# A change to a kernel

A Trainium2 kernel in raw Bass. Each change is traced through the code before it is run; then its result is given, and at the end why.

## The inputs

From the reference program:

~~~python
D_MODEL = 1024
BATCH = 1
SEQ = 128
DEPTH = 2
DEC_BATCH = 1
DEC_SEQ = 512
PAST_LEN = 128
GRID_W = 64
HEAD_DIM = 64
H_A = 4
H_B = 8
H_C = 8
KV_C = 2
NA_KH = 8
NA_KW = 16
ROPE_THETA = 10000.0
N_EXPERTS = 16
N_GROUPS = 4
EXPERTS_PER_GROUP = N_EXPERTS // N_GROUPS
TOP_K = 2
D_EXPERT = 256
Q_BLOCK = 128
N_BRANCH = 3
BRANCH_W = H_B * HEAD_DIM
LN_EPS = 1e-5
RMS_EPS = 1e-6
IN_SPLITS = (2 * H_A * HEAD_DIM, 2 * H_A * HEAD_DIM, H_A * 2 * HEAD_DIM,
             H_B * HEAD_DIM, H_B * HEAD_DIM, H_B * HEAD_DIM,
             H_C * HEAD_DIM, KV_C * HEAD_DIM, KV_C * HEAD_DIM)
V_PIECES = (2, 5, 8)
kernel_name = 'hybrid_diffusion_parallel_mixer_step'
~~~

The reference program's inputs, by name, type and shape:

~~~text
x_prompt: float32 [1, 128, 1024]
x_sample: float32 [1, 512, 1024]
c: float32 [1, 1024]
cache_a_k: float32 [1, 2, 128, 2, 4, 64]
cache_a_v: float32 [1, 2, 128, 4, 128]
cache_b_k: float32 [1, 2, 128, 8, 64]
cache_b_v: float32 [1, 2, 128, 8, 64]
cache_c_k: float32 [1, 2, 128, 2, 64]
cache_c_v: float32 [1, 2, 128, 2, 64]
c_ctx: float32 [1024]
w_mod: float32 [2, 1024, 6144]
b_mod: float32 [2, 6144]
w_in: float32 [2, 1024, 3840]
w_gate: float32 [2, 1024, 3072]
b_gate: float32 [2, 3072]
lam: float32 [2, 4, 64]
a_subln: float32 [2, 128]
rpb: float32 [2, 8, 15, 31]
c_qnorm: float32 [2, 64]
c_knorm: float32 [2, 64]
w_br: float32 [2, 3, 512, 1024]
w_o: float32 [2, 1024, 1024]
ln_g: float32 [2, 2, 1024]
ln_b: float32 [2, 2, 1024]
w_router: float32 [1024, 16]
router_bias: float32 [16]
moe_w1: float32 [2, 16, 1024, 256]
moe_w3: float32 [2, 16, 1024, 256]
moe_w2: float32 [2, 16, 256, 1024]
~~~

## The kernel

This version passes the check below. Parts that the changes do not touch are left out, as marked.

~~~python
import math
import numpy as np
import concourse.bass as bass
from concourse import mybir
from contextlib import ExitStack
D = 1024
KB = D // 128
DEPTH = 2
LAT = 4
NT = LAT + 1
CTX = LAT
TOK = NT * 128
LTOK = LAT * 128
HD = 64
NE = 16
# ... lines 16 to 21 left out
STRIPS = 4
# ... lines 23 to 42 left out
    for br in range(3):
# ... lines 44 to 52 left out
EXTRA = (2 * TOK - 1) // 128
# ... lines 54 to 60 left out
    for br in range(3):
# ... lines 62 to 119 left out
def build_kernel(nc, A, OUT):
    f32, bf16, u32, i32 = mybir.dt.float32, mybir.dt.bfloat16, mybir.dt.uint32, mybir.dt.int32
    ALU, ACT, AX = mybir.AluOpType, mybir.ActivationFunctionType, mybir.AxisListType
    ctx = ExitStack()
    def sb(name, shape):
        return ctx.enter_context(nc.sbuf_tensor(name, shape, f32))
    sems = []
    def sem(name):
        s = ctx.enter_context(nc.semaphore(name))
        sems.append(s)
        return s
    with ctx:
        ring = sb("ring", [128, SLOTS, PIECE])
        hT = sb("hT", [128, KB, TOK])
        zT = sb("zT", [128, KB, TOK])
        ident = sb("ident", [128, 128])
        sel = sb("sel", [128, 2 * STRIPS])
        cosT = sb("cosT", [128, LAT, HD])
        sinT = sb("sinT", [128, LAT, HD])
        mask = sb("mask", [128, LAT, 3 * GW])
        cs = sb("cs", [128, KB, 32])
        half = sb("half", [128, 16])
# ... lines 142 to 152 stand in the diff
        ones = ctx.enter_context(nc.sbuf_tensor("ones", [128, 128], bf16))
        tokid = ctx.enter_context(nc.sbuf_tensor("tokid", [128, NT, 2], bf16))
        selbf = ctx.enter_context(nc.sbuf_tensor("selbf", [128, NT, NE], bf16))
        iota1 = sb("iota1", [128, 128])
        ebase = sb("ebase", [128, 2, NE])
# ... lines 158 to 160 left out
        small_i = sb("small_i", [128, 2])
        nmax = sb("nmax", [128, 16])
        rsum = sb("rsum", [128, 16])
        rinv = sb("rinv", [128, 32])
        cmax, csum, cinv = sb("cmax", [128, 8]), sb("csum", [128, 8]), sb("cinv", [128, 8])
        cratio = sb("cratio", [128, 4])
        ratio = sb("ratio", [128, 2])
        small = sb("small", [128, 64])
        R = sb("R", [128, 27136])
        def area(start, size):
            return R[:, start:start + size]
# ... lines 172 to 191 left out
        lnst = area(26112, 16 * NT).rearrange("p (t a) -> p t a", t=NT)
        x = area(18944, 5120).rearrange("p (t n) -> p t n", t=NT)
        rows = area(0, 8192).rearrange("p (a n) -> p a n", a=8)
        G1 = area(8192, 2048).rearrange("p (v n) -> p v n", v=2)
        yg = area(10240, 512)
        h2 = area(13824, 2048).rearrange("p (s n) -> p s n", s=2)
        SH = area(15872, 2048).rearrange("p (v n) -> p v n", v=2)
        SC = area(24064, 2048).rearrange("p (v n) -> p v n", v=2)
        route = area(11264, 20 * NT * NE).rearrange("p (a t e) -> p a t e", a=20, t=NT)
# ... lines 201 to 206 stand in the diff
        xgT = zf[:, 3072:5120].rearrange("p (s k t) -> p s k t", s=2, k=KB)
        ysb = area(0, 2048).rearrange("p (s n) -> p s n", s=2)
# ... lines 209 to 213 left out
        in_ctx = area(2816 + NB * NE + 32, 2 * NB).rearrange("p (v b) -> p v b", v=2)
        gsel = [area(4096, 1024), area(17920, 1024)]
        Y2 = area(8704, 5120).rearrange("p (t n) -> p t n", t=NT)
        ps = ctx.enter_context(nc.psum_tensor("ps", [128, 8, 512], f32))
        rowsF = area(24064, 2048).rearrange("p (a n) -> p a n", a=2)
        def flat(bank, n):
            return ps[:, bank:bank + 2, :].rearrange("p b n -> p (b n)")[:, 0:n]
        sg = [zT[:], SG, SG]
        score_all = ps[:, 0:4, :].rearrange("p b n -> p (b n)")
        pair_score = score_all[:, 0:1792].rearrange("p (a n) -> p a n", a=2)[:, :, 0:640]
# ... lines 224 to 235 left out
        x_in, rows_in = sem("x_loaded"), sem("rows_loaded")
        x_out, new_k_out, new_v_out = sem("x_stored"), sem("new_k_stored"), sem("new_v_stored")
# ... lines 238 to 244 stand in the diff
        pe_first = sem("first_keys_scored")
        pe_score, pe_pt, pe_pv = sem("scores_ready"), sem("probs_transposed"), sem("values_mixed")
        pe_at = sem("diff_out_transposed")
        pe_gate, pe_br, pe_y = sem("gate_ready"), sem("branch_ready"), sem("y_ready")
        pe_rt, pe_h, pe_e = sem("router_ready"), sem("hidden_ready"), sem("expert_ready")
        v_chain = sem("dve_chain")
        a_mod, a_hT, a_copy, a_qk = sem("mod_rows_kept"), sem("hT_ready"), sem("unit_copied"), sem("qk_kept")
        a_exp, a_pt, a_oT, a_sg = sem("exp_ready"), sem("probsT_kept"), sem("diff_oT_kept"), sem("sigmoid_ready")
        a_rt, a_esg = sem("router_sigmoid"), sem("expert_sigmoid")
        mrow_out = sem("mod_rows_stored")
# ... lines 255 to 261 left out
        v_h2, v_rt, v_hot, v_idx, v_nmr = sem("h2_ready"), sem("chosen_ready"), sem("slot_onehot_ready"), sem("slot_tokens_ready"), sem("mean_ready")
# ... lines 263 to 265 left out
        v_sq, v_z, v_G, v_ln = sem("squares_summed"), sem("z_ready"), sem("gate_rows_kept"), sem("x_normed")
# ... lines 267 to 282 left out
            def step(self, ins, s, wait=True):
                ins.then_inc(s, 1)
                self.n[s.num] = self.n.get(s.num, 0) + 1
                if wait:
                    self.eng.wait_ge(s, self.n[s.num])
# ... lines 288 to 312 left out
        for br in range(3):
# ... lines 314 to 350 left out
        def further_ranks(ch, j):
            emask, rk = route[:, 12, 0, :], route[:, 13, :, 0]
            col = slice(j, j + 1) if isinstance(j, int) else j
# ... lines 354 to 371 left out
        def mod_turn(out):
            for b in range(4):
                last = nc.tensor.matmul(out[:, 8 * b:8 * b + 8], modraw[:, 128 * b:128 * b + 128], sel[:], start=True, stop=True)
            return last
        def mod_columns(ch, src):
            cols = modcol[:].rearrange("p (j b) v -> p j b v", b=4)
            biased = bmod[:, 0:16].rearrange("p (j b) -> p j b", b=4).unsqueeze(3).to_broadcast([128, STRIPS, 4, 2])
            ch.step(nc.vector.tensor_tensor(cols, src.rearrange("p (b j v) -> p j b v", b=4, v=2), biased, ALU.add), v_chain)
            shift, scale = modcol[:, 0:KB, :], modcol[:, KB:2 * KB, :]
            ch.step(nc.vector.tensor_scalar(scale, scale, 1.0, None, ALU.add), v_chain)
            term = small[:, 40:56].rearrange("p (k v) -> p k v", v=2)
            gain, offset = (lncol[:, a, :].unsqueeze(2).to_broadcast([128, KB, 2]) for a in range(2))
            ch.step(nc.vector.tensor_tensor(term, scale, offset, ALU.mult), v_chain)
            ch.step(nc.vector.tensor_tensor(shift, shift, term, ALU.add), v_chain)
            ch.step(nc.vector.tensor_tensor(scale, scale, gain, ALU.mult), v_mod)
# ... lines 387 to 420 left out
        for layer in range(DEPTH):
            pieces, n_pieces = STREAM[layer], len(STREAM[layer])
            last_layer = layer + 1 == DEPTH
            tail_slots = [slot_of(layer, i) for i in range(n_pieces - 3, n_pieces)]
            with nc.Block() as block:
                @block.sync
                def _(sp):
                    if layer == 0:
                        sp.dma_start(cs[:], A["cs"]).then_inc(cs_in, 16)
                        sp.dma_start(sel[:], A["sel"]).then_inc(sel_in, 16)
# ... lines 431 to 435 left out
                    def load(i, lay, at):
                        s = slot_of(layer, i)
                        sp.dma_start(ring[:, s, :], A["wall"][lay, at]).then_inc(full[s], 16)
# ... lines 439 to 450 left out
                    if last_layer:
                        sp.dma_start(rowsF[:], A["last_rows"]).then_inc(last_rows_in, 16)
# ... lines 453 to 461 left out
                def _(pool):
                    ch = Chain(pool)
                    if layer == 0:
                        ch.step(nc.gpsimd.memset(half[:], -0.5), g_half)
                        pool.wait_ge(pe_mod, 1)
                        pool.dma_start(zf[:, 0:256 + 2 * NT], A["counting"]).then_inc(count_in, 16)
                        for n, t in names:
                            pool.dma_start(t[:], A[n]).then_inc(consts_in, 16)
# ... lines 470 to 474 left out
                    def load_bias(b):
                        pool.dma_start(WB[:], A["bias"][layer, 2 * b:2 * b + 2].rearrange("s p r u -> p s r u")).then_inc(bias_in, 16)
# ... lines 477 to 486 left out
                    for br in range(3):
# ... lines 488 to 490 left out
                        elif layer:
                            for t in range(NT):
                                pool.wait_ge(a_n, t + 1)
                            pool.dma_start(A["x_state"].rearrange("t p n -> p t n"), x[:]).then_inc(x_out, 16)
                        pool.dma_start(KT[:, 0:ns, 640:768], A["cache_kT"][layer, br][:, 0:ns, :]).then_inc(cache_k_in, 16)
                        pool.dma_start(V[:, 5, 0:vw], A["cache_v"][layer, br][:, 0:vw]).then_inc(cache_v_in, 16)
# ... lines 497 to 505 left out
                        for c in CHUNKS[br]:
# ... lines 507 to 529 left out
                            if typ in ("v", "kv"):
                                pool.wait_ge(a_copy, AU.index(i) + 1)
                                pool.dma_start(OUT[("av", "bv", "cv")[br]][layer], V[:, CTX, 0:vw]).then_inc(new_v_out, 16)
# ... lines 533 to 544 left out
                    pool.dma_start(rows[:], A["rows"][layer]).then_inc(rows_in, 16)
                    pool.wait_ge(mrow_out, 16 * 2 * STRIPS)
                    def spread(dst, q, s):
                        for v in range(2):
                            pool.dma_start(dst[:, v, :], A["mrows"][v, q].partition_broadcast(128)).then_inc(s, 16)
# ... lines 550 to 552 left out
                    if not last_layer:
                        pool.wait_ge(v_z, 3 * KB)
                        pool.dma_start(par[:], A["par"][layer + 1]).then_inc(next_par_in, 16)
# ... lines 556 to 558 left out
                    def gather(e, s):
                        pool.indirect_dma_start(out=xg[:, s, :], out_offset=None, in_=A["h_rows"],
                                                in_offset=bass.IndirectOffsetOnAxis(ap=idx[:, e:e + 1], axis=0)).then_inc(xg_in[s], 16)
                    pool.wait_ge(h_out[0], 16 * ((NT + 1) // 2))
                    pool.wait_ge(h_out[1], 16 * (NT // 2))
                    def gather_weights(e):
                        if e >= 3:
                            pool.wait_ge(v_y, e - 2)
                        pool.indirect_dma_start(out=slot_w[:, e, :], out_offset=None, in_=A["comb"],
                                                in_offset=bass.IndirectOffsetOnAxis(ap=idx[:, e:e + 1], axis=0)).then_inc(wg_in[e % 3], 16)
                    for e in range(NB):
# ... lines 570 to 573 left out
                        if e == 2:
                            pool.wait_ge(v_h2, NT)
# ... lines 576 to 599 left out
                def _(pe):
# ... lines 601 to 612 left out
                    def mm(out, w, m, start, stop, frees=True, **kw):
                        ins = nc.tensor.matmul(out, w, m, start=start, stop=stop, **kw)
                        if frees and owed[0]:
                            owed[0] -= 1
                            ins.then_inc(freed, 1)
                        return ins
                    n_mod = [0]
                    def mod_piece(k, bank):
                        if k == 0 and n_mod[0]:
                            pe.wait_ge(a_mod, n_mod[0])
                        w = take("mod")
                        last = mod_strips(k, bank, w, mm)
                        if k == KB - 1:
                            last.then_inc(pe_mod, 1)
                            n_mod[0] += 1
                        used(1)
                    def sum_partials(g):
                        pe.wait_ge(v_freed, KB * g)
                        if n_mod[0]:
                            pe.wait_ge(a_mod, n_mod[0])
# ... lines 633 to 653 left out
                    if layer == 0:
# ... lines 655 to 663 left out
                        pe.wait_ge(a_mod, 1)
                        mod_turn(ps[:, 7, :]).then_inc(pe_ext, 1)
# ... lines 666 to 724 left out
                    def fill(br, n):
                        for _ in range(n):
                            h, k = divmod(filled[0] - 16 * KB * br, KB)
                            m, part = divmod(h, 2)
                            if k == 0:
                                if h < 2:
                                    if n_mod[0]:
                                        pe.wait_ge(a_mod, n_mod[0])
# ... lines 733 to 887 left out
                                used(1)
                    for br in range(3):
# ... lines 890 to 911 stand in the diff
                            if i >= 4:
                                pe.wait_ge(v_ln, i - 3)
                            for k in range(KB):
                                if i == 0:
                                    pe.wait_ge(v_z, 2 * KB + k + 1)
                                w = take("o", (2 * n if t < NT - 1 else 0) + k // 4).rearrange("p (k n) -> p k n", k=4)[:, k % 4, :]
                                last = mm(ps[:, out_bank(i), :], zT[:, k, 128 * t:128 * t + 128], w, k == 0, k == KB - 1, frees=k < KB - 1)
# ... lines 919 to 943 stand in the diff
                                         start=d == 1, stop=False, skip_group_check=True)
                    nc.tensor.matmul(ps[:, 4, 0:NT * NE], lt[:], selbf[:].rearrange("p t e -> p (t e)"), start=False, stop=True, skip_group_check=True)
# ... lines 946 to 955 left out
                    def transpose_tokens(e):
# ... lines 957 to 959 left out
                        for k in range(KB):
                            last = nc.tensor.transpose(ps[:, 2 + k // 4, 128 * (k % 4):128 * (k % 4) + 128],
                                                       xg[:, e % 3, 128 * k:128 * k + 128], ident[:])
                        last.then_inc(pe_xg, 1)
                    def hidden(e, j, w):
                        w = w.rearrange("p (k n) -> p k n", k=8)
                        for m in range(2):
                            for k in range(KB):
                                last = mm(ps[:, e % 2, 128 * (2 * j + m):128 * (2 * j + m) + 128], w[:, k, 128 * m:128 * m + 128],
                                          xgT[:, e % 2, k, :], k == 0, k == KB - 1, frees=k < KB - 1)
                        return last
                    def expert_out(e, w):
# ... lines 972 to 975 left out
                        for n in range(2):
                            for m in range(2):
                                last = mm(ps[:, 4 + n, :], he[:, e % 2, m, :], w[:, m, 512 * n:512 * n + 512], m == 0, m == 1, frees=False)
# ... lines 979 to 984 stand in the diff
                        if e >= 2:
# ... lines 986 to 1003 left out
                def _(act):
# ... lines 1005 to 1008 left out
                    n_mod = [0]
                    def keep_mod(bank):
                        act.wait_ge(pe_mod, n_mod[0] + 1)
                        if layer == 0 and n_mod[0]:
                            act.wait_ge(pe_ext, 1)
                        if n_stored[0]:
                            act.wait_ge(mrow_out, 16 * STRIPS * n_stored[0])
# ... lines 1016 to 1018 left out
                    def store_mod(g):
                        for j in range(STRIPS):
                            q, half_row = divmod(STRIPS * (g - 1) + j, 2)
                            act.dma_start(A["mrows"][:, q, 512 * half_row:512 * half_row + 512], modraw[32 * j:32 * j + 2, :]).then_inc(mrow_out, 16)
# ... lines 1023 to 1036 left out
                    if layer == 0:
                        act.dma_start(ident[:], A["ident"]).then_inc(ident_in, 16)
                        for t in range(NT):
                            act.dma_start(x[:, t, :], A["x"][t]).then_inc(xt_in[t], 16)
                        act.dma_start(par[:], A["par"][0]).then_inc(par_in, 16)
# ... lines 1042 to 1123 left out
                    def gates(br, hs):
                        for h in hs:
# ... lines 1126 to 1133 left out
                            ch.step(nc.scalar.activation(sg[br][:, m, 320 * part:320 * part + 320], ps[:, 6 + part, 0:320], ACT.Tanh,
                                                         scale=0.5, bias=bgate[:, 8 * br + m:8 * br + m + 1]), a_sg)
# ... lines 1136 to 1160 left out
                    def keep_out(u):
# ... lines 1162 to 1164 left out
                        ch.step(nc.scalar.copy(dst, src.rearrange("p (b t) -> p b t", b=4) if u == 0 else src), a_oT)
                    def attend(br):
# ... lines 1167 to 1175 left out
                                keep_out(unit_done(s - 3))
                        if br == 0:
# ... lines 1178 to 1200 stand in the diff
                        act.wait_ge(pe_xg, e + 1)
                        if e >= 2:
                            act.wait_ge(pe_h, e - 1)
                        ch.step(nc.scalar.copy(xgT[:, e % 2].rearrange("p k t -> p (k t)"), flat(2, 1024)), a_xg)
                    def store_output(e):
                        act.wait_ge(v_y, e + 1)
                        act.dma_start(A["y_rows"][e], ysb[:, e % 2, :]).then_inc(y_out[e % 2], 16)
                    keep_tokens(0)
                    act.wait_ge(v_w, 1)
                    act.dma_start(A["comb"].rearrange("(t p) e -> p t e", p=128), route[:, 7]).then_inc(w_out, 16)
# ... lines 1211 to 1223 left out
                def _(dve):
                    ch = Chain(dve)
                    V_ = nc.vector
                    def lambdas():
# ... lines 1228 to 1230 left out
                        ch.step(V_.reduce_sum(small[:, 0:2], lp, axis=AX.X), v_lam)
# ... lines 1232 to 1236 left out
                    def negated_mean(t):
                        dve.wait_ge(g_rs, t + 1)
                        ch.step(V_.tensor_scalar(lnst[:, t, 14:15], lnst[:, t, 12:13], lnst[:, t, 15:16], -1.0, ALU.mult, ALU.mult), v_nmr)
                    def modulate_half(t):
                        v = int(t == CTX)
                        dve.wait_ge(pe_xT, 2 * t + 2)
# ... lines 1243 to 1248 stand in the diff
                        for v in range(2):
                            ch.step(V_.memset(unit_col[:, v, v:v + 1], 1.0), v_chain)
                        ch.step(V_.tensor_scalar(cexp, cexp, 1.0, None, ALU.add), v_cs)
                        ch.step(V_.reciprocal(cexp, cexp), v_cs)
                        ch.step(V_.tensor_tensor(cs[:], cs[:], cexp, ALU.mult), v_cs)
                        dve.wait_ge(par_in, 16)
                        dve.wait_ge(pe_ext, 1)
                        mod_columns(ch, ps[:, 7, 0:32])
                        dve.wait_ge(a_raw, LAT)
                        for k in range(KB):
                            ch.step(V_.tensor_scalar(hT[:, k, 0:512], hT[:, k, 0:512], modcol[:, KB + k, 0:1], modcol[:, k, 0:1], ALU.mult, ALU.add), v_hT)
# ... lines 1260 to 1302 left out
                    def unit(i):
# ... lines 1304 to 1325 left out
                        else:
                            both = tok[:, q % 2, 0:256].rearrange("p (h a d) -> p h a d", h=2, a=2)
# ... lines 1328 to 1442 left out
                    def norm_output(u):
# ... lines 1444 to 1448 left out
                        ch.step(V_.tensor_tensor(tok[:, u % 2, :].rearrange("p (h d) -> p h d", h=4), a,
                                                 subln.unsqueeze(1).to_broadcast([128, 4, 128]), ALU.mult), v_anorm)
# ... lines 1451 to 1462 left out
                                norm_output(done)
                    for br in range(3):
# ... lines 1465 to 1470 stand in the diff
                            g = sg[br][:, m, :]
                            if br == 0:
# ... lines 1473 to 1478 left out
                    for v in range(2):
                        ch.step(V_.tensor_tensor(G1[:, v, :], G1[:, v, :], rows[:, 0, :], ALU.add), v_G)
                    if layer:
                        for k in (3, 4):
                            ch.step(V_.tensor_scalar(rows[:, k, :], rows[:, k, :], ALPHA, None, ALU.mult), v_G)
                    def second_modulation():
                        dve.wait_ge(g_in, 16 * 4)
                        for v in range(2):
                            ch.step(V_.tensor_tensor(SH[:, v, :], SH[:, v, :], rows[:, 1, :], ALU.add), v_G)
                            ch.step(V_.scalar_tensor_tensor(SC[:, v, :], SC[:, v, :], 1.0, rows[:, 2, :], ALU.add, ALU.add), v_G)
# ... lines 1489 to 1494 stand in the diff
                        v = int(t == CTX)
                        dve.wait_ge(xt_in[t], 16 if layer else 32)
                        if layer:
                            ch.step(V_.tensor_tensor(x[:, t, :], x[:, t, :], rows[:, 3, :], ALU.mult), v_chain)
                            ch.step(V_.tensor_tensor(x[:, t, :], x[:, t, :], rows[:, 4, :], ALU.add), v_chain)
                        for n in range(2):
# ... lines 1501 to 1504 left out
                            if layer:
                                ch.step(V_.tensor_tensor(x[:, t, cols], x[:, t, cols], yg, ALU.add), v_ln)
                            else:
                                ch.step(V_.scalar_tensor_tensor(x[:, t, cols], x[:, t, cols], ALPHA, yg, ALU.mult, ALU.add), v_ln)
                            half_stats(ch, t, n)
# ... lines 1510 to 1519 stand in the diff
                    def tiny(k):
                        return route[:, 18 + k // 4, :, 4 * (k % 4):4 * (k % 4) + 4]
                    def op2(dst, a, b, op):
                        ch.step(V_.tensor_tensor(dst, a, b, op), v_chain)
# ... lines 1524 to 1531 stand in the diff
                    T = [tiny(k) for k in range(8)]
# ... lines 1533 to 1536 left out
                    op2(T[4], more2[:, :, :, 0], more2[:, :, :, 1], ALU.add)
                    op2(T[5], both2[:, :, :, 0], both2[:, :, :, 1], ALU.max)
                    op2(T[4], T[4], T[5], ALU.max)
                    def first_best(dst, v, idx, n, tmp, top):
                        ch.step(V_.reduce_max(top, v, axis=AX.X), v_chain)
                        op2(tmp, v, wide(top, n), ALU.is_equal)
                        op2(tmp, tmp, idx.unsqueeze(1).to_broadcast([128, NT, n]), ALU.mult)
                        ch.step(V_.reduce_max(top, tmp, axis=AX.X), v_chain)
                        op2(dst, tmp, wide(top, n), ALU.is_equal)
                    top = T[7][:, :, 0:1]
                    first_best(T[0], T[4], eidx[:, NE - 4:NE], 4, T[1], top)
# ... lines 1548 to 1553 left out
                    both, w_, rank1, rk1, er = (plane(k) for k in (6, 7, 8, 9, 11))
# ... lines 1555 to 1604 left out
                    for k in range(2):
# ... lines 1606 to 1610 left out
                        op2(t1, t0, code.unsqueeze(1).to_broadcast([128, EXTRA, 64]), ALU.mult)
                        ch.step(V_.reduce_sum(ovf[:, k, 0:EXTRA].unsqueeze(2), t1, axis=AX.X), v_chain)
# ... lines 1613 to 1618 left out
                    op2(er, rank1, ebase[:, 0, :].unsqueeze(1).to_broadcast([128, NT, NE]), ALU.add)
                    ch.step(V_.tensor_scalar(rank1, rank1, 128.0, None, ALU.is_gt), v_chain)
                    op2(rank1, rank1, delta.unsqueeze(1).to_broadcast([128, NT, NE]), ALU.mult)
                    op2(er, er, rank1, ALU.add)
                    for k, hot1 in enumerate((one, two)):
                        op2(val, er, hot1, ALU.mult)
                        ch.step(V_.reduce_sum(T[0][:, :, 0:1], val, axis=AX.X), v_chain)
                        ch.step(V_.tensor_copy(yrow[:, k, :], T[0][:, :, 0]), v_yrow)
                    if not last_layer:
                        dve.wait_ge(next_par_in, 16)
                        dve.wait_ge(pe_ext, 1 + (layer == 0))
                        mod_columns(ch, ps[:, 4, 384:416])
                    def keep_output(e):
                        dve.wait_ge(wg_in[e % 3], 16 * (e // 3 + 1))
                        if e == NE:
                            extra_weight(ch)
                        dve.wait_ge(a_gsel, e + 1)
# ... lines 1636 to 1667 left out
            with nc.If(n_extra > 1):
                with nc.Fori(1, n_extra) as j:
                    with nc.Block() as block:
                        @block.sync
                        def _(sp):
                            first = sp.value_load(ovi[0:1, bass.ds(j, 1)], min_val=0, max_val=3 * (NE - 1))
                            for n, s in enumerate(tail_slots):
                                sp.dma_start(ring[:, s, :], A["wall"][layer, first + (MOE0 + n)]).then_inc(full[s], 16)
# ... lines 1676 to 1678 left out
                        def _(pool):
                            pool.wait_ge(v_idx, 1)
                            pool.indirect_dma_start(out=xg[:, 0, :], out_offset=None, in_=A["h_rows"],
                                                    in_offset=bass.IndirectOffsetOnAxis(ap=idx[:, NE:NE + 1], axis=0)).then_inc(xg_in[0], 16)
                            pool.indirect_dma_start(out=slot_w[:, NE, :], out_offset=None, in_=A["comb"],
                                                    in_offset=bass.IndirectOffsetOnAxis(ap=idx[:, NE:NE + 1], axis=0)).then_inc(wg_in[0], 16)
# ... lines 1685 to 1715 left out
                        def _(act):
                            act.wait_ge(pe_xg, 1)
                            nc.scalar.copy(xgT[:, 0].rearrange("p k t -> p (k t)"), flat(2, 1024)).then_inc(a_xg, 1)
                            act.wait_ge(pe_h, 1)
                            nc.scalar.activation(sig.rearrange("p m t -> p (m t)"), ps[:, 0, 0:256], ACT.Tanh, scale=0.5).then_inc(a_esg, 1)
                            act.wait_ge(v_G, 1)
                            nc.scalar.activation(gsel[NE % 2], G2[:, 0, :], ACT.Copy, scale=in_ctx[:, 1, NE:NE + 1]).then_inc(a_gsel, 1)
                            act.wait_ge(v_y, 1)
                            act.dma_start(A["y_rows"][NE + j], ysb[:, 0, :]).then_inc(extra_out, 16)
# ... lines 1725 to 1805 left out
    return (np.ascontiguousarray(a.transpose(1, 0, 2).astype(np.float32)) for a in (c, s))
# ... lines 1807 to 1820 left out
def lay_out(i):
    f = np.float32
    L = DEPTH
# ... lines 1824 to 1853 left out
    for l in range(L):
        for n, p in enumerate(WALL):
            if p[0] == "mod":
                wall[l, n] = i["w_mod"][l][128 * p[2]:128 * p[2] + 128, 2048 * p[1]:2048 * p[1] + 2048]
            elif p[0] == "in":
                if p[1] < 7:
                    w = i["w_in"][l][512 * p[2]:512 * p[2] + 512, 512 * p[1]:512 * p[1] + 512]
                    if p[1] < 2:
                        w = w.reshape(512, 2, 4, HD).transpose(0, 2, 1, 3).reshape(512, 512)
# ... lines 1863 to 1874 left out
            elif p[0] == "w3":
                wall[l, n] = kparts(i["moe_w3"][l, p[1]], 0, DE)
# ... lines 1877 to 1883 stand in the diff
    par[:, :, 200:264] = i["c_qnorm"][:, None, :]
    par[:, :, 264:328] = i["c_knorm"][:, None, :]
    par[:, :, 328:584] = i["lam"].reshape(L, 1, 256)
    for l in range(L):
        init = 0.8 - 0.6 * math.exp(-0.3 * l)
        par[l, :, 584], par[l, :, 585] = init, 1.0 - init
    a["par"] = par
    rows = np.empty((L, 8, D), f)
    for l in range(L):
        for n, q in enumerate((2, 3, 4)):
            rows[l, n] = i["b_mod"][l, D * q:D * q + D]
        gain, offset = (i["ln_g"][l - 1, 1], i["ln_b"][l - 1, 1]) if l else (np.ones(D, f), np.zeros(D, f))
        rows[l, 3], rows[l, 4] = gain, offset
        rows[l, 5], rows[l, 6] = i["ln_g"][l, 0], i["ln_b"][l, 0]
# ... lines 1898 to 1903 stand in the diff
    cv = np.zeros((L, 3, 128, 512), f)
    ka = i["cache_a_k"][0]
# ... lines 1906 to 1914 left out
    cv[:, 0] = i["cache_a_v"][0].reshape(L, 128, 512)
    cv[:, 1] = i["cache_b_v"][0].reshape(L, 128, 512)
    cv[:, 2, :, 0:128] = i["cache_c_v"][0].reshape(L, 128, 128)
    a["cache_kT"], a["cache_v"] = ck, cv
    pad = np.full((L, 8, 15, 3 * GW + GW + 15), FAR, f)
# ... lines 1920 to 1926 left out
def kernel(**inputs):
# ... lines 1928 to 1932 left out
    A = {k[3:]: nc.dram_tensor(k, v.shape, f32, kind="ExternalInput").ap() for k, v in arrays.items()}
    A["x_state"] = nc.dram_tensor("x_state", (NT, 128, D), f32, kind="Internal").ap()
    A["h_rows"] = nc.dram_tensor("h_rows", (TOK, D), f32, kind="Internal").ap()
    A["y_rows"] = nc.dram_tensor("y_rows", (NE + EXTRA, 128, D), f32, kind="Internal").ap()
    A["comb"] = nc.dram_tensor("comb", (TOK, NE), f32, kind="Internal").ap()
    A["mrows"] = nc.dram_tensor("mrows", (2, 4, D), f32, kind="Internal").ap()
# ... lines 1939 to 1950 left out
~~~

## The check

Each version is built for the chip and then run in the instruction-level simulator with its race detector on. The run must end, and the outputs must be finite and agree with the reference within bounds. A version can fail by a data race, a semaphore race, a deadlock, NaN or inf, wrong values, a read of memory that it has not written, or a refusal by the build. The simulator fills memory that was never written with NaN and refuses most reads of bytes that still belong to an earlier tile.

## Change 1, to the kernel above

~~~diff
--- before.py
+++ after.py
@@ -142,11 +142,12 @@
         wr = sb("wr", [128, KB, NE])
         rbias = sb("rbias", [128, NE])
         eidx = sb("eidx", [128, NE])
-        par = sb("par", [128, 48 + 24 + 128 + 64 + 64 + 256 + 2 + 2 * KB])
+        par = sb("par", [128, 48 + 24 + 128 + 64 + 64 + 256 + 2 + 4 * KB])
         bmod, bgate = par[:, 0:48], par[:, 48:72]
         subln, qnw, knw = par[:, 72:200], par[:, 200:264], par[:, 264:328]
         lam, laminit = par[:, 328:584], par[:, 584:586]
         lncol = par[:, 586:602].rearrange("p (a k) -> p a k", a=2)
+        own_lncol = par[:, 602:618].rearrange("p (a k) -> p a k", a=2)
         nlam = sb("nlam", [128, 1])
         modcol = sb("modcol", [128, 16, 2])
         lt = ctx.enter_context(nc.sbuf_tensor("lt", [128, 128], bf16))
@@ -201,6 +202,14 @@
         ovf = area(12864, 2 * (EXTRA + 1)).rearrange("p (a j) -> p a j", a=2)
         ovq = area(12960, 6 * 64).rearrange("p (a c) -> p a c", a=6)
         ovt = area(8192, 2 * EXTRA * 64).rearrange("p (a j c) -> p a j c", a=2, j=EXTRA)
+        cols2 = area(17920, 32).rearrange("p (v q k) -> p v q k", v=2, q=2)
+        wr_gain = area(17952, 256).rearrange("p (v k e) -> p v k e", v=2, k=KB)
+        wr_shift = area(18208, 256).rearrange("p (v k e) -> p v k e", v=2, k=KB)
+        wr_part = area(18464, 64).rearrange("p (a v e) -> p a v e", a=2, v=2)
+        wr_sum = area(18528, 64).rearrange("p (a v e) -> p a v e", a=2, v=2)
+        onesf = area(18592, 128)
+        logit = area(18720, NT * NE).rearrange("p (t e) -> p t e", t=NT)
+        cols_term = area(18800, 16).rearrange("p (v k) -> p v k", v=2)
         G2 = area(15872, 2048).rearrange("p (v n) -> p v n", v=2)
         zf = zT[:].rearrange("p k t -> p (k t)")
         xg = zf[:, 0:3072].rearrange("p (s n) -> p s n", s=3)
@@ -238,7 +247,8 @@
         pe_mod, pe_ext = sem("mod_rows_summed"), sem("mod_columns_turned")
         v_cs, a_cs = sem("conditions_gated"), sem("conditions_exp")
         a_raw, v_hT = sem("raw_x_transposed_kept"), sem("hT_modulated_by_dve")
-        pe_hT, a_h2T = sem("h2_transposed"), sem("h2T_kept")
+        pe_hT, a_h2T = sem("new_x_transposed"), sem("new_xT_kept")
+        cols_in, v_wr, pe_wr, v_logit = sem("second_modulation_columns_loaded"), sem("router_weights_scaled"), sem("router_sums_ready"), sem("logits_ready")
         a_raw_c = sem("raw_rows_kept")
         a_n, v_first = sem("normed_x_ready"), sem("x_centred")
         pe_xT, pe_acc, pe_tp = sem("x_transposed"), sem("projected"), sem("qk_transposed")
@@ -890,22 +900,26 @@
                         project(br)
                         attend(br)
                         merge(br)
-                    def transpose_h2(t):
-                        pe.wait_ge(v_h2, t + 1)
+                    def transpose_new_x(t, n):
+                        pe.wait_ge(v_ln, 2 * t + n + 1)
                         if t:
                             pe.wait_ge(a_h2T, t)
-                        for k in range(KB):
-                            last = nc.tensor.transpose(ps[:, 6 + k // 4, 128 * (k % 4):128 * (k % 4) + 128],
-                                                       h2[:, t % 2, 128 * k:128 * k + 128], ident[:])
+                        for k in range(4 * n, 4 * n + 4):
+                            last = nc.tensor.transpose(ps[:, 6 + n, 128 * (k % 4):128 * (k % 4) + 128],
+                                                       x[:, t, 128 * k:128 * k + 128], ident[:])
                         last.then_inc(pe_hT, 1)
                     if layer == 0:
                         pe.wait_ge(consts_in, 16 * len(names))
                     def router(t):
-                        pe.wait_ge(a_h2T, t + 1)
                         for k in range(KB):
-                            last = mm(ps[:, 5, NE * t:NE * t + NE], hT[:, k, 128 * t:128 * t + 128], wr[:, k, :], k == 0, k == KB - 1,
+                            if k % 4 == 0:
+                                pe.wait_ge(a_h2T, t + 1 + (t == NT - 1 and k == 4))
+                            last = mm(ps[:, 5, NE * t:NE * t + NE], hT[:, k, 128 * t:128 * t + 128], wr_gain[:, int(t == CTX), k, :], k == 0, k == KB - 1,
                                       frees=k < KB - 1)
                         last.then_inc(pe_rt, 1)
+                    def router_sums():
+                        pe.wait_ge(v_wr, 14)
+                        nc.tensor.matmul(ps[:, 5, 128:192], onesf, wr_part.rearrange("p a v e -> p (a v e)"), start=True, stop=True).then_inc(pe_wr, 1)
                     for t in range(NT):
                         for n in range(2):
                             i = 2 * t + n
@@ -919,25 +933,24 @@
                             last.then_inc(pe_y, 1)
                             if t == NT - 1:
                                 used(2)
-                        if t:
-                            transpose_h2(t - 1)
-                            if t > 1:
-                                router(t - 2)
+                            if t == NT - 1 and n == 0:
+                                for h in range(2):
+                                    transpose_new_x(t - 1, h)
+                        if 0 < t < NT - 1:
+                            for h in range(2):
+                                transpose_new_x(t - 1, h)
+                        if t == 1:
+                            router_sums()
+                        if t > 1:
+                            router(t - 2)
+                    for h in range(2):
+                        transpose_new_x(NT - 1, h)
                     router(NT - 2)
+                    router(NT - 1)
                     if not last_layer:
                         pe.wait_ge(v_ln, 8)
-                        for k in range(4):
+                        for k in range(5):
                             mod_piece(k, 1)
-                    transpose_h2(NT - 1)
-                    if not last_layer:
-                        for k in range(4, 6):
-                            mod_piece(k, 1)
-                    router(NT - 1)
-                    if not last_layer:
-                        for k in range(6, KB):
-                            mod_piece(k, 1)
-                        pe.wait_ge(a_mod, n_mod[0])
-                        mod_turn(ps[:, 4, 384:512]).then_inc(pe_ext, 1)
                     pe.wait_ge(v_rt, 1)
                     for d in range(1, NT):
                         nc.tensor.matmul(ps[:, 4, NE * d:NT * NE], ones[:], selbf[:, 0:NT - d, :].rearrange("p t e -> p (t e)"),
@@ -979,6 +992,12 @@
                         last.then_inc(pe_e, 1)
                     for e in range(3):
                         fill_slots(e)
+                        if e == 0 and not last_layer:
+                            for k in range(5, KB):
+                                mod_piece(k, 1)
+                    if not last_layer:
+                        pe.wait_ge(a_mod, n_mod[0])
+                        mod_turn(ps[:, 4, 384:512]).then_inc(pe_ext, 1)
                     transpose_tokens(0)
                     for e in range(NB):
                         pe.wait_ge(a_xg, e + 1)
@@ -1178,23 +1197,32 @@
                             keep_out(4)
                     for br in range(3):
                         project(br)
+                        if br == 2:
+                            act.wait_ge(mrow_out, 16 * 2 * STRIPS)
+                            for v in range(2):
+                                with nc.allow_non_contiguous_dma(reason="columns of two rows"):
+                                    act.dma_start(cols2[:, v], A["mrows"][v, 1:3].rearrange("q (k p) -> p q k", p=128)).then_inc(cols_in, 16)
                         attend(br)
                         if layer == 0 and br == 0:
                             for lo in range(NE + 1, NE + EXTRA, 4):
                                 n = min(4, NE + EXTRA - lo)
                                 act.dma_start(A["y_rows"][lo:lo + n], A["x"][0:n]).then_inc(y_init, 16)
-                    def keep_h2(t):
+                    def store_h2(t):
                         act.wait_ge(v_h2, t + 1)
                         act.dma_start(A["h_rows"][128 * t:128 * t + 128, :], h2[:, t % 2, :]).then_inc(h_out[t % 2], 16)
-                        act.wait_ge(pe_hT, t + 1)
-                        ch.step(nc.scalar.copy(hT[:, :, 128 * t:128 * t + 128], flat(6, 1024).rearrange("p (k t) -> p k t", k=KB)), a_h2T)
                     act.wait_ge(v_z, 3 * KB)
                     for t in range(NT):
                         act.dma_start(x[:, t, :], (A["x_state"] if layer else A["x"])[t]).then_inc(xt_in[t], 16)
-                    for t in range(NT):
-                        keep_h2(t)
-                    act.wait_ge(pe_rt, NT)
-                    ch.step(nc.scalar.activation(route[:, 0].rearrange("p t e -> p (t e)"), ps[:, 5, 0:NT * NE], ACT.Exp, scale=-1.0), a_rt)
+                    for t in range(NT - 1):
+                        store_h2(t)
+                        act.wait_ge(pe_hT, 2 * t + 2)
+                        ch.step(nc.scalar.copy(hT[:, :, 128 * t:128 * t + 128], flat(6, 1024).rearrange("p (k t) -> p k t", k=KB)), a_h2T)
+                    for n in range(2):
+                        act.wait_ge(pe_hT, 2 * NT - 1 + n)
+                        ch.step(nc.scalar.copy(hT[:, 4 * n:4 * n + 4, 128 * CTX:128 * CTX + 128], ps[:, 6 + n, :].rearrange("p (k t) -> p k t", k=4)), a_h2T)
+                    act.wait_ge(v_logit, NT)
+                    ch.step(nc.scalar.activation(route[:, 0], logit, ACT.Tanh, scale=0.5), a_rt)
+                    store_h2(NT - 1)
                     if not last_layer:
                         keep_mod(1)
                     def keep_tokens(e):
@@ -1243,6 +1271,20 @@
                         for k in range(KB // 2, KB):
                             ch.step(V_.tensor_scalar(hT[:, k, 128 * t:128 * t + 128], ps[:, 5, 128 * (k % 4):128 * (k % 4) + 128],
                                                      modcol[:, KB + k, v:v + 1], modcol[:, k, v:v + 1], ALU.mult, ALU.add), v_hT)
+                    def scale_router():
+                        dve.wait_ge(cols_in, 32)
+                        both = lambda a: a.unsqueeze(1).to_broadcast([128, 2, KB])
+                        shift, scale = cols2[:, :, 0, :], cols2[:, :, 1, :]
+                        ch.step(V_.tensor_tensor(shift, shift, both(bmod[:, 3 * KB:4 * KB]), ALU.add), v_wr)
+                        ch.step(V_.scalar_tensor_tensor(scale, scale, 1.0, both(bmod[:, 4 * KB:5 * KB]), ALU.add, ALU.add), v_wr)
+                        ch.step(V_.tensor_tensor(cols_term, scale, both(own_lncol[:, 1, :]), ALU.mult), v_wr)
+                        ch.step(V_.tensor_tensor(shift, shift, cols_term, ALU.add), v_wr)
+                        ch.step(V_.tensor_tensor(scale, scale, both(own_lncol[:, 0, :]), ALU.mult), v_wr)
+                        for v in range(2):
+                            for a, (w, col) in enumerate(((wr_gain, scale), (wr_shift, shift))):
+                                ch.step(V_.tensor_tensor(w[:, v], wr[:], col[:, v, :].unsqueeze(2).to_broadcast([128, KB, NE]), ALU.mult), v_wr)
+                                ch.step(V_.reduce_sum(wr_part[:, a, v, :].unsqueeze(2), w[:, v].rearrange("p k e -> p e k"), axis=AX.X), v_wr)
+                        ch.step(V_.memset(onesf, 1.0), v_wr)
                     if layer == 0:
                         dve.wait_ge(a_cs, 1)
                         ch.step(V_.memset(unit_col, 0.0), v_chain)
@@ -1465,6 +1507,8 @@
                         project(br)
                         attend(br)
                         for m in range(KB):
+                            if br == 2 and m == 3:
+                                scale_router()
                             dve.wait_ge(a_sg, 16 * br + 2 * m + 2)
                             dve.wait_ge(pe_br, KB * br + m + 1)
                             src = flat(6 * (m % 2), 640)
@@ -1489,6 +1533,12 @@
                             ch.step(V_.tensor_tensor(h2[:, v, :], rows[:, 6, :], SC[:, v, :], ALU.mult), v_G)
                             ch.step(V_.tensor_tensor(SH[:, v, :], SH[:, v, :], h2[:, v, :], ALU.add), v_G)
                             ch.step(V_.tensor_tensor(SC[:, v, :], SC[:, v, :], rows[:, 5, :], ALU.mult), v_G)
+                    def offset_logits(t):
+                        v = int(t == CTX)
+                        ch.step(V_.tensor_scalar(lnst[:, t, 14:15], lnst[:, t, 12:13], lnst[:, t, 15:16], -1.0, ALU.mult, ALU.mult), v_chain)
+                        ch.step(V_.scalar_tensor_tensor(logit[:, t, :], wr_sum[:, 0, v, :], lnst[:, t, 14:15], wr_sum[:, 1, v, :], ALU.mult, ALU.add), v_chain)
+                    def scale_h2(t):
+                        ch.step(V_.scalar_tensor_tensor(h2[:, t % 2, :], h2[:, t % 2, :], lnst[:, t, 15:16], SH[:, int(t == CTX), :], ALU.mult, ALU.add), v_h2)
                     second_modulation()
                     normed = NT if layer else 0
                     for t in range(NT):
@@ -1510,10 +1560,21 @@
                         whole_stats(ch, t)
                         if t >= 2:
                             dve.wait_ge(h_out[t % 2], 16 * (t // 2))
-                            dve.wait_ge(pe_hT, t - 1)
                         ch.step(V_.scalar_tensor_tensor(h2[:, t % 2, :], x[:, t, :], lnst[:, t, 12:13], SC[:, v, :], ALU.subtract, ALU.mult), v_chain)
                         dve.wait_ge(g_rs, normed + t + 1)
-                        ch.step(V_.scalar_tensor_tensor(h2[:, t % 2, :], h2[:, t % 2, :], lnst[:, t, 15:16], SH[:, v, :], ALU.mult, ALU.add), v_h2)
+                        if t == 1:
+                            dve.wait_ge(pe_wr, 1)
+                            ch.step(V_.tensor_copy(wr_sum.rearrange("p a v e -> p (a v e)"), ps[:, 5, 128:192]), v_chain)
+                            for u in range(2):
+                                offset_logits(u)
+                        if t > 1:
+                            offset_logits(t)
+                        if t < NT - 1:
+                            scale_h2(t)
+                    for t in range(NT):
+                        dve.wait_ge(pe_rt, t + 1)
+                        ch.step(V_.scalar_tensor_tensor(logit[:, t, :], ps[:, 5, NE * t:NE * t + NE], lnst[:, t, 15:16], logit[:, t, :], ALU.mult, ALU.add), v_logit)
+                    scale_h2(NT - 1)
                     dve.wait_ge(a_rt, 1)
                     def plane(k):
                         return route[:, k]
@@ -1524,8 +1585,7 @@
                     def wide(a, n):
                         return a.to_broadcast([128, NT, n])
                     score, selv, m_, val, one, two = (plane(k) for k in range(6))
-                    ch.step(V_.tensor_scalar(score, score, 1.0, None, ALU.add), v_chain)
-                    ch.step(V_.reciprocal(score, score), v_chain)
+                    ch.step(V_.tensor_scalar(score, score, 0.5, 0.5, ALU.mult, ALU.add), v_chain)
                     op2(selv, score, rbias[:].unsqueeze(1).to_broadcast([128, NT, NE]), ALU.add)
                     grp = selv.rearrange("p t (g e) -> p t g e", g=4)
                     pairs = selv.rearrange("p t (q b) -> p t q b", b=2)
@@ -1877,7 +1937,7 @@
             else:
                 wall[l, n] = kparts(i["moe_w2"][l, p[1]], 0, D)
     a["wall"] = wall
-    par = np.empty((L, 128, 586 + 2 * KB), f)
+    par = np.empty((L, 128, 586 + 4 * KB), f)
     par[:, :, 0:48] = i["b_mod"].reshape(L, 48, 128).transpose(0, 2, 1)
     par[:, :, 48:72] = i["b_gate"].reshape(L, 24, 128).transpose(0, 2, 1)
     par[:, :, 72:200] = i["a_subln"][:, None, :]
@@ -1898,6 +1958,8 @@
         rows[l, 7] = i["b_mod"][l, 5 * D:6 * D]
         par[l, :, 586:586 + KB] = gain.reshape(KB, 128).T
         par[l, :, 586 + KB:586 + 2 * KB] = offset.reshape(KB, 128).T
+        par[l, :, 586 + 2 * KB:586 + 3 * KB] = i["ln_g"][l, 0].reshape(KB, 128).T
+        par[l, :, 586 + 3 * KB:586 + 4 * KB] = i["ln_b"][l, 0].reshape(KB, 128).T
     a["rows"] = np.broadcast_to(rows[:, None], (L, 128, 8, D))
     a["last_rows"] = np.broadcast_to(np.stack([i["ln_g"][L - 1, 1], i["ln_b"][L - 1, 1]]), (128, 2, D))
     ck = np.zeros((L, 3, 128, 4, 128), f)
~~~

### Trace

1. Hunks in the diff's order.
- `par` grows to 618 columns, with `own_lncol` at 602:618.
- New views at R 17920..18816: `cols2`, `wr_gain`, `wr_shift`, `wr_part`, `wr_sum`, `onesf`, `logit`, `cols_term`.
- New semaphores `cols_in`, `v_wr`, `pe_wr`, `v_logit`.
- PE: transposes of `x` by halves into banks 6 and 7; router reads `wr_gain`; `router_sums` writes bank 5 columns 128:192; mod pieces are split 5 + 3 around `fill_slots(0)`; `mod_turn` moves after the fills.
- ACT: two column DMAs from `mrows`; `store_h2`; split copies for CTX; Tanh from `logit`.
- DVE: `scale_router`, `offset_logits`, `scale_h2`, and a logit loop over `pe_rt`.
- Host: `par` gains the layer's own gain and offset columns.

2. Do the areas fit? `cols2` is 2*2*8=32, ending at 17952. `wr_gain` and `wr_shift` are 256 each, ending at 18464. `wr_part` and `wr_sum` are 64 each, ending at 18592. `onesf` ends at 18720, `logit` (80) at 18800, `cols_term` (16) at 18816. `x` starts at 18944, and SH ends at 17920. The only printed sharer is `gsel[1]`, which is filled in the expert phase after routing. Attention's own areas are in left-out lines and cannot be judged.

3. Is the algebra right? Old h2 = (x-mean)*SC*rs + SH, with SC=(1+scale+b)*ln_g and SH=shift+b+ln_b*(1+scale+b). `scale_router` forms scale+1+b, then term=scale*ln_b, shift+=term, scale*=ln_g, in that order. The logit is rs*(x·wr_gain) - mean*rs*sum(wr_gain) + sum(wr_shift). `offset_logits` builds the last two terms from `wr_sum[:,0,v]` and `wr_sum[:,1,v]`, and the final operation adds the first. `wr_part` index a=0 is gain and a=1 is shift, so they match. Tanh(0.5z)*0.5+0.5 equals the old sigmoid.

4. Which modulation rows and biases? `store_mod` writes q=0..3, and `rows[0..2]` hold b_mod chunks 2, 3, 4. `mrows[v,1:3]` is therefore chunks 3 and 4. The biases `bmod[:,24:32]` and `bmod[:,32:40]` are those same chunks in column form. Row element 128k+p goes to partition p, matching `par`'s transpose.

5. Can `par` be overwritten under `scale_router`? Pool loads the next `par` after `v_z` reaches 24. DVE runs `scale_router` at br 2, m=3, before the last merge step, and every step waits. Safe.

6. The column DMA waits `mrow_out` 128, the full 8 stores of 16. Could ACT wait on its own later store? The placement of the two `store_mod` calls is left out; Pool uses the same total, but after its branch loop. This stays open. `cols_in` collects 2*16 and DVE waits 32, the complete sum, so the shared semaphore is sound.

7. `v_wr` count: 5 steps, then 2*2*2=8, then the memset: 14. `router_sums` waits 14. DVE passes these before the output phase, so the PE wait is met.

8. The PE/DVE/ACT cycle by hand. t=0: y0 and y1 feed DVE's `v_ln` 1, 2. t=1: y2 and y3 are issued, transposes of x0 wait `v_ln` 1 and 2, then `router_sums` gives `pe_wr`. DVE at t=1 needs `pe_wr`, which needs only `v_ln` 2. At t=2 PE transposes x1 with `v_ln` 3, 4 and `a_h2T` 1; ACT's copy 0 needs `v_h2` 1 and `pe_hT` 2, both from tile 0. For t=4, i=8 needs `v_ln` 5, then x3 needs `v_ln` 7, 8, whose y6 and y7 were issued already. Transposes of x4 need `v_ln` 9, 10 and `a_h2T` 4, and copy 3 needs `v_h2` 4, which DVE gave before `v_ln` 9. No cycle.

9. CTX halves: `pe_hT` reaches 9 after half 0 and 10 after half 1, and ACT waits 9 and 10. `a_h2T` becomes 5, then 6. `router(4)` waits 5 at k=0 and 6 at k=4. While ACT reads bank 6, PE writes bank 7, which is a different bank. Exact.

10. Tail: DVE's logit loop gives `v_logit` 5, ACT's Tanh gives `a_rt`, and DVE then has `scale_h2(4)` before its `a_rt` wait. ACT stores h2(4) next and only then enters `keep_mod(1)`. PE reaches pieces 5..7 after `fill_slots(0)`, which depends on routing, already released by `a_rt`. Pool's `h_out` totals 48 and 32 are issued before `keep_mod`. No circle in printed lines.

11. Removed waits: `dve.wait_ge(pe_hT, t - 1)` guarded PE's reading of h2. PE now reads `x`, and the DMA's reading is still guarded by `h_out[t % 2]` at 16 for t=2, 3 and 32 for t=4. `x[:,t,half]` is final at its `v_ln` step, and h2 is formed without writing it.

12. Bank 5. `router_sums` closes its group before `router(0)` starts, so clearing bits loses no partial sum, and each router group also closes before the next. But is DVE's copy of columns 128:192 ordered before `router(0)`? PE needs `v_ln` 4 and `a_h2T` 1, both earlier than that copy. Likewise DVE reads columns of t=0 after `pe_rt` 1 while `router(4)` may be writing the bank. The columns are disjoint, so no value is overwritten. The Trainium skill's PSUM page, however, makes simultaneous accesses to one bank and quadrant a collision at different addresses too. This is a real exposure.

13. Does it overlap in time? At t=1 DVE still has stats, a 1024-wide operation and `g_rs` to do after `v_ln` 4, whereas PE has four or eight transposes and eight 16-column matmuls; PE probably finishes first. At the end, `router(4)` needs two transposes halves and ACT copies, and DVE again has stats and a wide operation first. The margin is small but probably positive. No printed wait settles it.

14. Bank 1 holds the mod partials across `fill_slots(0)`. Its target bank is left out. `mod_turn` writes bank 4 from column 384 after the rank sums were needed for the fills, and `pe_ext` still precedes DVE's `mod_columns`.

15. Operands: PE reads fp32 `onesf` and `wr_part` from SBUF and writes 64 columns to one bank. Each logit operation has one PSUM tensor. The column DMA is non-contiguous but permitted by its context and takes 2048 short runs. Legal.

16. Weighing: algebra, counts and waits close. The riskiest new access is DVE's bank 5 read beside router writes; byte overlap is closed by `dve.wait_ge(pe_rt, t + 1)`, while bank-level overlap rests on timing. Second is the left-out use of 17920..18816. A pass is somewhat more likely than a data race.

Verdict before the run: it passes the check (chance of passing: 60 in 100).

### Result

The version failed with a data race.

~~~text
PsumBankConflict: PSUM bank conflict (core 0): PE WRITE(ps) and the earlier DVE READ(ps) both use PSUM bank 5, partitions 0-31, and nothing orders them: the earlier instruction is DVE instruction #549 and engine PE is only synchronized with DVE instructions through #544.
Prior Instruction I-7328 : DVE TensorCopy wait:S[router_sums_ready]>=1 out=[dt.float32@R_set+18528:[[27136, 128], [1, 64]]] in=[dt.float32@ps_set+2688:[[4096, 128], [1, 64]]]  update:S[dve_chain]++1
Current Instruction I-3444 :  PE Matmult wait:S[new_xT_kept]>=1 out=[dt.float32@ps_set+2560:[[4096, 128], [1, 16]]] in=[dt.float32@R_set+17952:[[27136, 128], [1, 16]], dt.float32@hT_set:[[5120, 128], [1, 128]]] start_tensor_calc=True stop_tensor_calc=False tile_size=(128, 128) tile_position=(0, 0) 
~~~

## Trying a fix

Step 12 found it: DVE #549 copies `ps[:, 5, 128:192]` while `router(0)` writes bank 5, and PE knows DVE only through #544. PE must wait for that copy. The logit loop's `pe_rt` wait of `t + 1` has the same slip against later routers.

~~~diff
--- before.py
+++ after.py
@@ -912,4 +912,6 @@
                         pe.wait_ge(consts_in, 16 * len(names))
                     def router(t):
+                        if t == 0:
+                            pe.wait_ge(v_wr, 15)
                         for k in range(KB):
                             if k % 4 == 0:
@@ -1565,5 +1567,5 @@
                         if t == 1:
                             dve.wait_ge(pe_wr, 1)
-                            ch.step(V_.tensor_copy(wr_sum.rearrange("p a v e -> p (a v e)"), ps[:, 5, 128:192]), v_chain)
+                            ch.step(V_.tensor_copy(wr_sum.rearrange("p a v e -> p (a v e)"), ps[:, 5, 128:192]), v_wr)
                             for u in range(2):
                                 offset_logits(u)
@@ -1572,6 +1574,6 @@
                         if t < NT - 1:
                             scale_h2(t)
+                    dve.wait_ge(pe_rt, NT)
                     for t in range(NT):
-                        dve.wait_ge(pe_rt, t + 1)
                         ch.step(V_.scalar_tensor_tensor(logit[:, t, :], ps[:, 5, NE * t:NE * t + NE], lnst[:, t, 15:16], logit[:, t, :], ALU.mult, ALU.add), v_logit)
                     scale_h2(NT - 1)
~~~

The copy becomes `v_wr` step 15, and `router(0)` starts only after it; the copy needs `pe_wr`, issued earlier on PE, so no circle forms. Waiting for all NT routers puts every logit read after the last bank 5 write, and `router(4)` needs only `v_ln` 10 and ACT copies that DVE has already released. The main remaining risk is a hidden conflict around the moved mod pieces and `mod_turn`, whose neighbours in `fill_slots` are left out. Chance of passing: 77 in 100.

The patched version failed with a data race.

~~~text
PsumBankConflict: PSUM bank conflict (core 0): DVE READ(ps) and the earlier PE WRITE(ps) both use PSUM bank 4, partitions 0-31, and nothing orders them: the earlier instruction is PE instruction #2308 and engine DVE is only synchronized with PE instructions through #2304. Two engines may not access one 2048-byte PSUM bank within the same 32-partition quadrant at the same time, reads included and whether or not their bytes overlap (here partitions 0-127 on PE and 0-127 on DVE): the bank is one single-ported RAM per partition and the hardware does not arbitrate. On trn2 the NEFF runs to completion and NRT reports TRAINIUM_NC_ERROR_TYPE_PSUM_COLLISION (NRT_EXEC_COMPLETED_WITH_ERR, code 1004), a colliding read can return corrupted data and a colliding Activation or DVE write is mostly dropped; measured for every pairing of a PE write, an Activation read or write and a DVE read or write in one block, clean across quadrants and across banks. Order the two with a semaphore wait, or put them on different banks. (neuron-cc's scheduler fences such pairs, in a pass concourse does not run; Tile 
~~~

### A second try, on top of the first

The bank 5 message is gone, and a bank 4 fault that it hid shows. PE #2308 wrote before an unordered DVE read that knows PE through #2304. The gap is four, the number of matmuls in one `mod_turn`, which change 1 moved behind the fills; #2305 to #2308 are likely those. The message is cut before the instruction lines. The read likely comes after DVE's wait for `fill_slots(2)`. It cannot follow the `pe_ext` wait before `mod_columns`, since that wait would cover #2308. Old code wrote the turned columns before the rank sums, so DVE had already learned of them. PE must now hold `mod_turn` until DVE's earlier bank 4 reads finish. The second `v_yrow` step is the last printed step before that wait, and each step waits, so it covers them.

~~~diff
--- before.py
+++ after.py
@@ -1000,4 +1000,5 @@
                     if not last_layer:
                         pe.wait_ge(a_mod, n_mod[0])
+                        pe.wait_ge(v_yrow, 2)
                         mod_turn(ps[:, 4, 384:512]).then_inc(pe_ext, 1)
                     transpose_tokens(0)
~~~

With `v_yrow` at 2, every DVE read placed before the `pe_ext` wait is complete, and `mod_columns` still follows the turned columns. DVE should reach `v_yrow` 2 on the three fills PE has already issued. A deadlock would follow only if left-out DVE code before it needs a later fill or `transpose_tokens(0)`, and an unseen `v_yrow` step elsewhere would weaken the count. Neither seems likely; another hidden conflict is the remaining doubt. Chance of passing: 77 in 100.

The patched version passed the check.

The run confirms that the three edits together leave no conflict the check reports; it was not run on a chip. It cures the races by waits, but no run tested the logit wait alone. That bank 4's read came after DVE's wait for `fill_slots(2)` stayed a guess at left-out lines. The second message is cut before its instruction lines, so that PE #2308 belongs to `mod_turn` is inferred from the gap of four and from the pass with the wait in front of it. The first forecast's "last bank 5 write" is false: `expert_out` writes `ps[:, 4 + n, :]` later. Given up: logit reads between routers, and `mod_turn` beside DVE work before `v_yrow` 2.

## Why change 1 failed

The rule comes from the message and the Trainium skill's PSUM page: accesses by different engines to one bank and quadrant must be ordered, even at disjoint columns. Before the change, ACT read the router results after `act.wait_ge(pe_rt, NT)`, and no printed DVE read of bank 5 stood between routers.

The second fault falls under the same rule in bank 4. A wait on `pe_ext` orders only what DVE does after it. While `mod_turn` came ahead of the rank sums on PE's queue, any DVE wait for later PE work covered it as well. Moved behind the fills and still in bank 4, it needs an order of its own with the DVE reads that come before `pe_ext`.

A chip would be exposed too: if the accesses overlap, the skill page gives `PSUM_COLLISION`, status 1004, and mostly wrong data for the reader. Whether they would overlap on a given run was not tested.

The trace in hindsight. Step 12 reached the exact pair and said that PE's waits are "both earlier than that copy". Step 13 then set this aside with "PE probably finishes first" and "The margin is small but probably positive", and step 16 wrote that "bank-level overlap rests on timing" although it also said that "algebra, counts and waits close", which was false for the waits. Estimated durations cannot stand in for an order. The stated check includes a race detector, and "No printed wait settles it" was already the finding.

Step 16 said of `dve.wait_ge(pe_rt, t + 1)` only that it closes byte overlap. That holds for the logit reads, but the bank needs more. The wait orders a read after its own router and does nothing for the t=1 copy. In the final loop it leaves reads of bank 5 unordered with later routers, a pair that step 12 had named. The patched version waits for `NT` there.

Step 14 looked at the moved `mod_turn` only against the rank sums and `mod_columns`. It did not ask which DVE reads of bank 4 might come before the `pe_ext` wait, and the second run failed on bank 4.

To carry over. When a change adds or moves an engine's read or write of a PSUM bank, take each access by another engine to the same bank and quadrant, at any columns, before it and after it. Find the waits or barriers that order the two; if there are none, it is a race, whatever the estimated timing.
